# A change to a kernel

A Trainium2 kernel in raw Bass. Each change is traced through the code before it is run; then its result is given, and at the end why.

## The inputs

From the reference program:

~~~python
D_MODEL = 1024
BATCH = 1
SEQ = 256
DEPTH = 2
CONV_DIM = 512
CONV_WIDTH = 3
NSA_HEADS = 8
NSA_GROUPS = 2
HEADS_PER_GROUP = NSA_HEADS // NSA_GROUPS
HEAD_DIM = 64
ROT_DIM = HEAD_DIM // 4
ROPE_THETA = 500000.0
CMP_BLOCK = 32
CMP_STRIDE = 16
CMP_HIDDEN = 256
SLC_BLOCK = 64
N_SELECT = 16
WINDOW = 512
MEM_LEN = 256
MEM_HEADS = 4
MEM_HEAD_DIM = 128
D_FF = 2816
Q_BLOCK = 128
EPS = 1e-6
NEG = -1e30
BIG = 1e30
SPLIT_SIZES = (CONV_DIM, CONV_DIM, CONV_DIM, NSA_HEADS * HEAD_DIM, 6 * NSA_GROUPS * HEAD_DIM, 3 * NSA_HEADS, MEM_HEADS * MEM_HEAD_DIM, 3 * D_MODEL)
MIX_IN = 3 * CONV_DIM + NSA_HEADS * HEAD_DIM + 6 * NSA_GROUPS * HEAD_DIM + 3 * NSA_HEADS + MEM_HEADS * MEM_HEAD_DIM + 3 * D_MODEL
RMS_EPS = 1e-6
SSD_HEAD_DIM = 64
SSD_D_INNER = D_MODEL
SSD_HEADS = SSD_D_INNER // SSD_HEAD_DIM
SSD_GROUPS = 4
SSD_D_STATE = 128
SSD_CONV = 4
SSD_CHUNK = 256
SSD_CONV_DIM = SSD_D_INNER + 2 * SSD_GROUPS * SSD_D_STATE
DIL_HEAD_DIM = 64
DIL_HEADS_PER_GROUP = 8
def setup_inputs(seed=0):
    out = dict(first_inputs(seed))
    for name, value in second_inputs(seed + 1).items():
        if name != "x":
            out[name + "_2"] = value
    return out
def setup_inputs(seed=0):
    import zlib
    import numpy as np
    out = dict(_drawn_inputs(seed))
    spreads = {}
    factors = {'mem_norm': 6.194,
     'cmp_pos_k': 8.0,
     'cmp_k_b1': 31.362,
     'cmp_v_b1': 8.0,
     'even_conv_b_2': 8.0,
     'even_ssd_norm_w_2': 2.826,
     'even_q_norm_2': 8.0,
     'even_k_norm_2': 8.0,
     'odd_norm_w_2': 8.0,
     'odd_q_norm_2': 8.0,
     'odd_k_norm_2': 8.0}
    for name, (base, spread) in spreads.items():
        noise = np.random.default_rng([zlib.crc32(name.encode()), seed]).standard_normal(out[name].shape)
        drawn = base * np.exp(spread * noise) if base else spread * noise
        out[name] = jnp.asarray(drawn.astype(out[name].dtype))
    for name, factor in factors.items():
        out[name] = (out[name] * factor).astype(out[name].dtype)
    return out
~~~

## The kernel

This version passes the check below. Parts that the changes do not touch are left out, as marked.

~~~python
from contextlib import ExitStack
import concourse.bass as bass
import numpy as np
from concourse import mybir
F32 = mybir.dt.float32
F32R = mybir.dt.float32r
I32 = mybir.dt.int32
ALU = mybir.AluOpType
ACT = mybir.ActivationFunctionType
AX = mybir.AxisListType
P = 128
SEQ, NT = 256, 2
D, KD = 1024, 8
DEPTH = 2
FF = 2816
FT = FF // P
# ... lines 17 to 28 left out
CHUNK, SLOTS = 3072, 4
# ... lines 30 to 33 left out
FFN_CHUNKS, A_CHUNKS, B_CHUNKS, C_CHUNKS, D_CHUNKS = FT, 8, 1, 3, 4
# ... lines 35 to 45 left out
LAYER_CHUNKS = AT_FFN2 + FFN_CHUNKS
EVEN_IN, EVEN_OUT = 22, 4
ODD_B, ODD_A, ODD_OUT = 8, 3, 3
AT_EA = DEPTH * LAYER_CHUNKS
AT_EO = AT_EA + EVEN_IN
AT_OB = AT_EO + EVEN_OUT
AT_OA = AT_OB + ODD_B
AT_OO = AT_OA + ODD_A
CHUNKS = AT_OO + ODD_OUT
# ... lines 55 to 61 stand in the diff
U_OUT, U_EO, U_OO = (3 * at for at in (AT_OUT, AT_EO, AT_OO))
N_OUT, N_EO, N_OO = KD, 12, 8
N_BRANCH = 12
N_FFN, N_A, N_B, N_GATE, N_OB, N_OA = 3 * FT, 24, 3, 24, 24, 8
EARLY_GATES = 4
AB_UNITS = [*range(U_A, U_A + N_A), *range(U_B, U_B + N_B)]
# ... lines 68 to 75 stand in the diff
    def tiles(kind, some):
        return [(kind, t) for t in some]
    order = block(0) + tiles("xbc", range(0, 5)) + block(1) + tiles("xbc", range(5, 10)) + block(2)
# ... lines 79 to 83 left out
EVEN_AT = {name: n for n, name in enumerate(EVEN_ORDER)}
N_EVEN = len(EVEN_ORDER)
TAIL_SPLIT = [*range(U_EVEN, U_EVEN + N_EVEN), *range(U_EO, U_EO + N_EO), *range(U_OB, U_OB + N_OB),
# ... lines 87 to 92 left out
assert 3 * LAYER_CHUNKS % HIGHS == 0 and U_B % HIGHS <= HIGHS - N_B
PLACES = 4
def place(u):
    for kind, first, n in (("gate", U_GATE, N_GATE), ("branch", U_BRANCH, N_BRANCH)):
        if first <= u < first + n:
# ... lines 98 to 103 stand in the diff
        return ("ring", u - U_OO - 2) if u - U_OO >= 4 else ("odd_out", u - U_OO)
    return "ring", u % HIGHS
def held_before(u):
# ... lines 107 to 129 stand in the diff
    [n for f in range(CF) for n in (("u", f), ("cg", f), ("bg", f))]
    + [("q", a) for a in range(4)] + [("kslc", 0), ("kwin", 0)]
    + [("kc", 0), ("vc", 0)] + [("qm", h) for h in range(4)]
)
ROPED = [("q", a) for a in range(4)] + [("kslc", 0), ("kwin", 0)]
MIX_UNITS = [("mem", h, 0) for h in range(4)] + [("nsa", a, branch) for a in range(4) for branch in range(2)]
EVEN_UNITS = [("dil", h, 0) for h in range(8)]
ODD_UNITS = [("moba", p, 0) for p in range(MOBA_H // 2)]
# ... lines 138 to 144 left out
def gates_at(s):
    first = EARLY_GATES + 2 * min(s, 8) + max(min(s, len(MIX_UNITS)) - 8, 0)
    return range(first, first + (2 if s < 8 else 1 if s < len(MIX_UNITS) else 0))
class Jobs:
    def __init__(self):
        self.turn = dict.fromkeys(BANKS, 0)
        self.count = [0] * 8
        self.number = {}
    def add(self, ring, *name):
        at = FIRST_BANK[ring] + self.turn[ring] % BANKS[ring]
# ... lines 155 to 159 left out
    def norm(self, name):
        for i in range(NT):
            for half in range(2):
                self.add("T", "norm", name, i, half)
# ... lines 164 to 195 left out
    for kind, at in MIX_TILES:
        j.add("G", kind, at)
    for kind, at in ROPED:
# ... lines 199 to 258 left out
FRONT = Jobs()
FRONT.norm("mem")
LAYER, TAIL = layer_jobs(), tail_jobs()
# ... lines 262 to 276 left out
    at, found = 0, {}
# ... lines 278 to 281 left out
def build(nc, weights, par, par2, const, posts, x_in, mem_in, pos_in, out):
    ctx = ExitStack()
    with ctx:
# ... lines 285 to 293 left out
        full = [sem(f"full{b}") for b in range(8)]
        free = [sem(f"free{b}") for b in range(8)]
        lay = [0]
        class Job:
            def __init__(self, *name, plus=0):
# ... lines 299 to 305 stand in the diff
                eng.wait_ge(self.free, self.round + 1)
            def wait_full(self, eng):
                eng.wait_ge(self.full, self.round + 1)
            def wait_emptied(self, eng):
                eng.wait_ge(self.free, self.round + 2)
# ... lines 311 to 313 left out
        class Split:
            def __init__(self, u, it=0):
# ... lines 316 to 323 stand in the diff
                before, rounds = ((DEPTH * len(LAYER_SPLIT), 0) if tail else
                                  (lay[0] * len(LAYER_SPLIT), lay[0] * (LAYER_CHUNKS // SLOTS)))
                before = before + it * (3 * SLOTS)
                self.slot, part = u // 3 % SLOTS, slice(u % 3 * UNIT, (u % 3 + 1) * UNIT)
                self.arrived = 16 * (rounds + it + (u // 3 // SLOTS + 1))
                self.room = before + (free_at + HIGHS)
                self.count = before + (n + 1)
# ... lines 331 to 337 stand in the diff
            eng.wait_ge(h_room, unit.room)
            eng.activation(unit.high, unit.raw, ACT.Copy).then_inc(h_ready, 1)
        def low_part(eng, u, it=0):
            unit = Split(u, it)
            eng.wait_ge(h_ready, unit.count)
            eng.tensor_tensor(unit.low, unit.raw, unit.high.bitcast(F32), ALU.subtract).then_inc(l_ready, 1)
        def input_low(eng, k, i, half):
            eng.wait_ge(nH_ready, 4 * (k - 1) + (2 * i + half + 1))
            ks = slice(4 * half, 4 * half + 4)
            eng.tensor_tensor(hL[:, i, ks, :], h_whole[:, i, ks, :], hH[:, i, ks, :].bitcast(F32), ALU.subtract)\
                .then_inc(nL_ready[i], 1)
# ... lines 349 to 352 left out
        ring, ring_r = two_names("ring", [P, SLOTS, CHUNK])
# ... lines 354 to 364 left out
        def A2(name):
            return p2[:, par2_at[name][0]:par2_at[name][1]]
        ident = C("ident")
        x = sb("x", [P, NT, D])
        xs, xs_r = two_names("xs", [P, NT, D])
# ... lines 370 to 373 left out
        ss, std, rstd = small[:, 2:4], small[:, 4:6], small[:, 6:8]
# ... lines 375 to 386 left out
        REGION = 22700
        region, region_r = two_names("region", [P, REGION])
# ... lines 389 to 402 left out
        at_y = r1.at
        yconvT, ynsaT, ymemT = r1.take(CF, SEQ), r1.take(4, SEQ), r1.take(4, SEQ)
        hmT = region[:, r1.at - 8 * SEQ:r1.at].rearrange("p (k t) -> p k t", k=KD)
        at_q = r1.at
# ... lines 407 to 412 left out
        at_mk = r1.at
# ... lines 414 to 418 left out
        at_h = r1.at
# ... lines 420 to 451 left out
        H_ring = region_r[:, 0:HIGHS * UNIT]
        highs = [H_ring[:, s * UNIT:(s + 1) * UNIT] for s in range(HIGHS)]
# ... lines 454 to 458 left out
        gate_highs = [region_r[:, at_h:at_h + UNIT], region_r[:, at_h + UNIT:at_h + 2 * UNIT],
                      act_r[:, :, :, :].rearrange("p a b t -> p (a b t)"),
                      region_r[:, at_q:at_q + UNIT]]
        def tiles_of(ap, n):
            return ap.rearrange("p (k t) -> p k t", k=n)
        mergedH = tiles_of(PTs_r[:, :, :].rearrange("p u n -> p (u n)")[:, 0:KD * SEQ], KD)
        mergedL = tiles_of(region_r[:, at_q:at_q + KD * SEQ], KD)
# ... lines 466 to 471 stand in the diff
        even_highs = [region_r[:, at_xtok:at_xtok + UNIT], region_r[:, at_xtok + UNIT:at_xtok + 2 * UNIT],
                      hH_buffer[:, 0:UNIT], hH_buffer[:, UNIT:2 * UNIT], None, None, None,
                      region_r[:, at_yt:at_yt + UNIT], region_r[:, at_yt + UNIT:at_yt + 2 * UNIT]]
        even_highs += [region_r[:, at_qk + n * UNIT:at_qk + (n + 1) * UNIT] for n in (3, 4, 5)]
        oddH = tiles_of(gpost_r[:, :, :].rearrange("p s n -> p (s n)"), KD)
        oddL = tiles_of(region_r[:, at_qk:at_qk + KD * SEQ], KD)
        odd_highs = [region_r[:, at_qk + n * UNIT:at_qk + (n + 1) * UNIT] for n in (3, 4, 5, 2)]
        yH = region_r[:, at_mk:at_mk + 12 * SEQ].rearrange("p (k t) -> p k t", k=12)
        yL = region_r[:, at_y:at_y + 12 * SEQ].rearrange("p (k t) -> p k t", k=12)
        y_whole = region[:, at_y:at_y + 12 * SEQ].rearrange("p (k t) -> p k t", k=12)
        branch_highs = [buffer[:, half * UNIT:(half + 1) * UNIT]
                        for buffer in (hH_buffer, xs_r[:, :, :].rearrange("p i n -> p (i n)")) for half in range(2)]
# ... lines 484 to 489 stand in the diff
        h_room = sem("h_room")
        nH_ready, nL_ready = sem("nH_ready"), [sem(f"nL_ready{i}") for i in range(NT)]
        yH_ready, yL_ready = sem("yH_ready"), sem("yL_ready")
        g_steps = sem("g_steps")
# ... lines 494 to 497 left out
        ident_in, const_in, par_in, par2_in = (sem(n) for n in ("ident_in", "const_in", "par_in", "par2_in"))
        x_here, mem_here, pos_here = sem("x_here"), sem("mem_here"), sem("pos_here")
        x_ready = sem("x_ready")
        std_ready = sem("std_ready")
        root_ready = sem("root_ready")
        xs_ready = sem("xs_ready")
# ... lines 504 to 521 left out
        class Own:
# ... lines 523 to 528 left out
            def settle(self):
                self.eng.wait_ge(self.sem, self.before + lay[0] * self.per_layer + self.n)
# ... lines 531 to 534 left out
        def layers(eng, body, counter=None):
# ... lines 536 to 547 left out
        def repeat(eng, n, body):
            with eng.Fori(0, n) as index:
                body(index)
# ... lines 551 to 584 left out
        def _(sp):
            lay[0] = 0
            first = P + 1
            sp.dma_start(rope_out[:, 0, :].bitcast(I32), pos_in[0].partition_broadcast(P)).then_inc(pos_here, 16)
            sp.dma_start(cst[:, 0:first], const[:, 0:first]).then_inc(ident_in, 16)
# ... lines 590 to 592 left out
            for s in range(SLOTS):
                sp.dma_start(ring[:, s, :], weights[s]).then_inc(w_full[s], 16)
            sp.dma_start(cst[:, first:], const[:, first:]).then_inc(const_in, 16)
            sp.dma_start(p2[:, :], par2).then_inc(par2_in, 16)
            def round_of_slots(r):
                for s in range(SLOTS):
                    sp.wait_ge(w_used[s], r + (s == LAST_SLOT))
                    sp.dma_start(ring[:, s, :], weights[r * SLOTS + s]).then_inc(w_full[s], 16)
# ... lines 601 to 603 left out
            for i in range(NT):
                for half in range(2):
                    Job("odd_out", 2 * i + half).wait_emptied(sp)
# ... lines 607 to 609 left out
        def _(pool):
            lay[0] = 0
            def norm_low(k):
                for half in range(2):
                    input_low(pool, k, 0, half)
            def lows(units):
                for u in units:
                    low_part(pool, u)
            lows(range(U_FFN1, U_FFN1 + AHEAD))
            def body():
                for j, slot in enumerate((0, 1, 0)):
                    norm_low(1 + j + 3 * lay[0])
                    if j == 2:
                        low_part(pool, U_FFN2 + AHEAD_2)
                    pool.wait_ge(x_ready, 2 + 6 * lay[0] + (2 if j == 2 else 0))
                    pool.dma_start(gpost[:, slot, :], posts[3 * lay[0] + j].partition_broadcast(P))\
                        .then_inc(gp_full[slot], 16)
                    if j == 1:
                        pool.wait_ge(l_ready, Split(U_GATE).count - 1)
# ... lines 629 to 636 stand in the diff
            norm_low(8)
        @block.tensor
        def _(pe):
            lay[0] = 0
            used = []
            def mm(bank, lhsT, rhs, start, stop, signal=None):
                ins = pe.matmul(bank, lhsT, rhs, start=start, stop=stop)
                if signal is not None:
                    ins.then_inc(signal, 1)
                elif used:
                    ins.then_inc(used.pop(0), 1)
            def turn(bank, tile, signal=None):
                ins = pe.transpose(bank, tile, ident)
                if signal is not None:
                    ins.then_inc(signal, 1)
                elif used:
                    ins.then_inc(used.pop(0), 1)
# ... lines 654 to 660 left out
            def norm(name, k, tiles=range(NT)):
                for i in tiles:
                    pe.wait_ge(xs_ready, NT * k + i + 1)
                    for half in range(2):
                        job = Job("norm", name, i, half)
                        job.wait_empty(pe)
                        for kk in range(4):
                            f = 4 * half + kk
                            turn(job.bank[:, kk * P:(kk + 1) * P], xs[:, i, f * P:(f + 1) * P],
                                 job.full if kk == 3 else None)
# ... lines 671 to 680 left out
            def products(out, lhs, rhs, start, stop, signal=None):
                pairs = ((0, 0), (0, 1), (1, 0))
                for n, (a, b) in enumerate(pairs):
                    mm(out, lhs[a], rhs[b], start and n == 0, stop and n == 2, signal if n == 2 else None)
            def split_tile(job, half, u, signal, it=0):
                unit = Split(u, it)
                to = job.bank[:, half * SEQ:(half + 1) * SEQ].rearrange("p (i t) -> p i t", i=NT)
                pe.wait_ge(h_ready, unit.count)
# ... lines 689 to 692 left out
                pe.wait_ge(l_ready, unit.count)
# ... lines 694 to 700 left out
            def ffn(f, k):
# ... lines 702 to 705 left out
                outs = [Job(("ffn_out", f), j) for j in range(4)]
                def up(t, it=0):
                    job = Job("ff", f, t, plus=2 * it)
                    job.wait_empty(pe)
                    ua, ub = at + (3 * t - 1 if t else 0), at + (3 * t if t else 1)
                    split_tile(job, 0, ua, h_room, it)
                    if ua % 3 == 2:
                        used.append(w_used[ua // 3 % SLOTS])
                    split_tile(job, 1, ub, job.full, it)
                    used.append(h_room)
                def down(t, it=0, first=False, last=False):
                    Job("ff", f, t, plus=2 * it).wait_emptied(pe)
                    u = at + (3 * t + 4 if t < FT - 1 else 3 * t + 2)
                    unit = Split(u, it)
                    pe.wait_ge(l_ready, unit.count)
                    for j, out_job in enumerate(outs):
                        i, half = j // 2, j % 2
                        if first:
                            out_job.wait_empty(pe)
                        products(out_job.bank, [g[:, t % 2, i * P:(i + 1) * P] for g in (gH, gL)],
                                 [w[:, half * 512:(half + 1) * 512] for w in (unit.high, unit.low)],
                                 first, last, out_job.full if last else h_room if j == 3 else None)
                    if last:
                        used.extend((w_used[u // 3 % SLOTS], h_room))
                both = [Job("ff", f, i) for i in range(NT)]
                def rows(i, some):
                    for kk in some:
                        unit = Split(at + kk // 2)
                        if i == 0:
                            pe.wait_ge(l_ready, unit.count)
# ... lines 736 to 752 left out
                def first_down(i):
                    Job("gT", i).wait_emptied(pe)
                    unit = Split(at + 4)
                    pe.wait_ge(l_ready, unit.count)
                    for half in range(2):
                        outs[2 * i + half].wait_empty(pe)
                        products(outs[2 * i + half].bank, [g[:, 0, i * P:(i + 1) * P] for g in (gH, gL)],
                                 [w[:, half * 512:(half + 1) * 512] for w in (unit.high, unit.low)],
                                 True, False, h_room if i and half else None)
                if f == 0:
                    up(0)
                    up(1)
                    down(0, first=True)
                else:
                    rows(0, range(KD))
                    norm(("ffn", f), k, [1])
                    rows(1, range(0, 4))
                    turned(0)
                    rows(1, range(4, KD))
# ... lines 772 to 783 stand in the diff
                    jobs = [Job("S", tag, s, b) for b in range(2)]
                    for job in jobs:
                        job.wait_empty(pe)
                    for n in range(NT):
                        for b, job in enumerate(jobs):
                            mm(job.bank[:, n * P:P + n * SEQ], q_of(s, b)[:, n * P:(n + 1) * P],
                               k_of(s, b)[:, 0:(n + 1) * P], True, True, job.full if n else None)
# ... lines 791 to 825 left out
                def branch_outputs(s):
# ... lines 827 to 842 left out
                    for n, (o, v, p, first) in enumerate(todo):
                        last = n == len(todo) - 1
# ... lines 845 to 884 left out
            def mixer(k):
# ... lines 886 to 910 left out
                def rotated():
                    if turn_next:
# ... lines 913 to 916 left out
                        pe.matmul(job.bank[:, 0:SEQ], C("rotate"), rope_in[:, ROPED.index((kind, at)), :],
                                  start=True, stop=True).then_inc(job.full, 1)
# ... lines 919 to 925 left out
                pe.wait_ge(l_ready, Split(U_B + N_B - 1).count)
# ... lines 927 to 1016 left out
                for m in range(KD):
                    for b in range(3):
# ... lines 1019 to 1024 left out
                        pe.wait_ge(l_ready, unit.count)
# ... lines 1026 to 1043 left out
            def project_rows(name, first, k, parts, before, i, some):
                jobs = [Job(name, 2 * i + half) for half in range(2)]
                for n in some:
                    unit = Split(first + n)
                    if i == 0:
                        before(n)
                        pe.wait_ge(l_ready, unit.count)
# ... lines 1051 to 1061 left out
            def token_block(name, c, u, last, weave=lambda j: None):
                jobs = [Job(name, c, i) for i in range(NT)]
                for kk in range(KD):
                    unit = Split(u + kk // 2)
                    if kk % 2 == 0:
                        pe.wait_ge(l_ready, unit.count)
# ... lines 1068 to 1093 left out
            def body():
# ... lines 1095 to 1110 left out
            def first_rows(i, some):
                for kk in some:
                    u = even_unit("eb", 0, kk // 2)
                    unit, job = Split(u), Job("eb", 0, i)
                    if i == 0:
                        pe.wait_ge(l_ready, unit.count)
# ... lines 1117 to 1139 left out
            pe.wait_ge(l_ready, unit.count)
# ... lines 1141 to 1185 left out
            def last_rows(n):
                u = even_unit("eb", 10, n)
                unit = Split(u)
                pe.wait_ge(l_ready, unit.count)
# ... lines 1190 to 1201 left out
            outs = [Job("scan", j) for j in range(4)]
            for n in range(9):
# ... lines 1204 to 1214 left out
                if n >= 1:
                    pe.wait_ge(decay_done, n)
                    for hh in range(2):
# ... lines 1218 to 1223 left out
                        last = h % 8 == 7
# ... lines 1225 to 1268 left out
            last = len(ODD_UNITS) - 1
# ... lines 1270 to 1291 left out
        def _(act_):
            lay[0] = 0
            own = Own(act_, sem("act_own"), ACT_OWN)
            def table(func):
                own(act_.activation(small[:, 15:16], eps4, func))
            def norm(k, source=x, after=None, tiles=range(NT)):
                for i in tiles:
                    if after is not None:
                        for half in range(2):
                            Job(after, 2 * i + half).wait_emptied(act_)
                    elif source is x:
                        act_.wait_ge(x_ready, NT * (k - 1) + i + 1)
                    own(act_.activation(junk, source[:, i, :], ACT.Square, accum_out=ss[:, i:i + 1]))
                    own.settle()
                    act_.activation(std[:, i:i + 1], ss[:, i:i + 1], ACT.Sqrt, bias=eps, scale=1.0 / D)\
                        .then_inc(std_ready, 1)
            def scale_first(n):
                act_.wait_ge(root_ready, n)
                act_.activation(xs[:, 0, :], x[:, 0, :], ACT.Copy, scale=rstd[:, 0:1]).then_inc(xs_ready, 1)
            def post(name, weight, tiles=range(NT)):
                for i in tiles:
                    for half in range(2):
                        Job(name, 2 * i + half).wait_full(act_)
                    y = psum[:, 4 + 2 * i:6 + 2 * i, :].rearrange("p b n -> p (b n)")
                    own(act_.activation(junk, y, ACT.Square, accum_out=pss[:, i:i + 1]))
                    own.settle()
                    act_.activation(pstd[:, i:i + 1], pss[:, i:i + 1], ACT.Sqrt, bias=eps if weight == 1.0 else eps4,
                                    scale=1.0 / (D * weight**2))\
                        .then_inc(post_std, 1)
            def split(first, lo, hi):
                for u in range(first + lo, first + hi):
                    high_part(act_, u)
            def norm_parts(name, tiles=range(NT)):
                for i in tiles:
                    for half in range(2):
                        Job("norm", name, i, half).wait_emptied(act_)
                        act_.activation(hH[:, i, 4 * half:4 * half + 4, :],
                                        h_whole[:, i, 4 * half:4 * half + 4, :], ACT.Copy).then_inc(nH_ready, 1)
            def ffn(f, k):
                if f == 0:
                    norm_parts(("ffn", f))
                first = U_FFN2 if f else U_FFN1
                split(first, AHEAD_2 + 1 if f else AHEAD, HIGHS)
                table(ACT.Silu)
                def silu(t, it=0):
                    job = Job("ff", f, t, plus=2 * it)
                    job.wait_full(act_)
                    act_.activation(sil[:, t % 2, :], job.bank[:, 0:SEQ], ACT.Silu).then_inc(sil_ready, 1)
                def body(it):
                    for c in range(SLOTS):
# ... lines 1342 to 1358 stand in the diff
            def attention(tag, units, extra=None):
                base = unit_base(tag)
                def exps(s):
# ... lines 1362 to 1365 left out
                    for n, ((a, b), c) in enumerate(todo):
# ... lines 1367 to 1371 left out
                def evacuate(s, branches):
                    kind = units[s][0]
                    for b in branches:
                        job = Job("PT", tag, s, b)
                        if b == 0 and s >= 2:
                            before, a, branch = units[s - 2]
# ... lines 1378 to 1393 left out
            def mixer(k):
# ... lines 1395 to 1513 left out
                for u in OUT_UNITS[5:]:
                    high_part(act_, u)
                split(U_FFN2, 0, AHEAD_2)
                for i in range(NT):
                    post("mixed", 1.0, [i])
                    if i == 1:
                        split(U_FFN2, AHEAD_2, AHEAD_2 + 1)
                    norm(k + 1, tiles=[i])
                    norm_parts(("ffn", 1), [i])
            act_.wait_ge(x_ready, 2)
            table(ACT.Sqrt)
            act_.wait_ge(mem_here, 16)
            norm(0, xs)
            act_.activation(small[:, 14:15], eps, ACT.Copy).then_inc(h_room, HIGHS - 1)
            act_.wait_ge(xs_ready, NT)
            act_.wait_ge(x_here, 16)
            norm(1)
            split(U_FFN1, 0, AHEAD)
            def body():
                ffn(0, 1 + 3 * lay[0])
# ... lines 1534 to 1541 stand in the diff
                highs_done[0] = max(highs_done[0], n)
            def convolved(t):
                act_.wait_ge(conv_done, t + 2)
                act_.activation(xbcT[:, t, :], cv[:, t % 2, :], ACT.Silu, bias=A2("cb")[:, t:t + 1])\
# ... lines 1546 to 1550 left out
            def tiles_convolved(some):
                for t in some:
                    highs_to(EVEN_AT["xbc", t] + HIGHS)
# ... lines 1554 to 1557 left out
            def block_copied(c, turned=((), (), (), ()), root_at=None):
                for j in range(4):
                    if j == root_at:
                        qk_root(1, 0, DIL_H)
                    highs_to(EVEN_AT["eb", c, j] + HIGHS)
                    for n in turned[j]:
                        qk, f = divmod(2 * n, 12)
                        job = Job("qkT", "dil", n)
                        copy(job, QK[:, qk, :, f * P:(f + 2) * P].rearrange("p i (t c) -> p t i c", t=2),
                             job.bank.rearrange("p (t i c) -> p t i c", t=2, i=NT), scale=A2(("qs_dil", "ks_dil")[qk]))
                for i in range(NT):
                    job = Job("eb", c, i)
                    if c < 6:
                        copy(job, QK[:, c // 3, i, c % 3 * 512:(c % 3 + 1) * 512], job.bank)
                    elif c < 9:
# ... lines 1573 to 1580 stand in the diff
            act_.wait_ge(gains_ready, 1)
            block_copied(0)
            tiles_convolved(range(0, 5))
# ... lines 1584 to 1598 left out
            own(act_.activation(neg_a, A2("alog"), ACT.Exp))
# ... lines 1600 to 1656 left out
            norm(8, after="even_out", tiles=[0])
            split(U_OB, 0, AHEAD)
            norm(8, after="even_out", tiles=[1])
# ... lines 1660 to 1696 left out
        def _(dve):
            lay[0] = 0
            own = Own(dve, sem("dve_own"), DVE_OWN)
            def scaled(i, k, source=x):
                dve.wait_ge(std_ready, NT * k + i + 1)
# ... lines 1702 to 1705 left out
            def norm(name, k, gain, dst=None, scale=None, tiles=range(NT)):
                def turned(i, half):
                    job = Job("norm", name, i, half)
                    job.wait_full(dve)
                    if dst is None:
                        to = h_whole[:, i, 4 * half:4 * half + 4, :]
                    else:
                        to = dst[:, 4 * half:4 * half + 4, i * P:(i + 1) * P]
                    tiles = job.bank.rearrange("p (k t) -> p k t", k=4)
                    if gain is None:
                        ins = dve.tensor_copy(to, tiles)
                    else:
                        ins = dve.tensor_tensor(to, tiles, bc(gain[:, 4 * half:4 * half + 4], 2, P), ALU.mult)
                    ins.then_inc(job.free, 1)
                if 0 in tiles:
                    turned(0, 0)
                    if scale == "early":
                        scaled(1, k)
                    turned(0, 1)
                    if scale == "late":
                        scaled(1, k)
                if 1 in tiles:
                    turned(1, 0)
                    turned(1, 1)
                if dst is None and 1 in tiles:
                    input_low(dve, k, 1, 0)
                    input_low(dve, k, 1, 1)
            def split(first, lo, hi):
                for u in range(first + lo, first + hi):
                    low_part(dve, u)
            def post(name, p, slot, loads, tiles=range(NT), root_of=None):
                dve.wait_ge(gp_full[slot], 16 * loads)
                for i in tiles:
                    dve.wait_ge(post_std, NT * p + i + 1)
                    own(dve.reciprocal(prstd[:, i:i + 1], pstd[:, i:i + 1]))
                    own.settle()
                    jobs = [Job(name, 2 * i + half) for half in range(2)]
                    for half, job in enumerate(jobs):
# ... lines 1744 to 1755 stand in the diff
                first = U_FFN2 if f else U_FFN1
                ahead = AHEAD_2 + 1 if f else AHEAD
                dve.wait_ge(l_ready, Split(first + ahead).count - 1)
                split(first, ahead, HIGHS)
                if f == 0:
                    dve.tensor_tensor(hmT, memT, bc(A("gmem"), 2, SEQ), ALU.mult).then_inc(hm_ready, 1)
                def gated(t, it=0):
                    job = Job("ff", f, t, plus=2 * it)
# ... lines 1764 to 1774 stand in the diff
                    dve.wait_ge(sil_ready, lay[0] * (2 * FT) + (f * FT + i) + 1)
                    dve.tensor_tensor(gT[:, i, :], sil[:, i, :], job.bank[:, SEQ:2 * SEQ], ALU.mult).then_inc(job.free, 1)
                def first_parts(i):
                    job = Job("gT", i)
                    before = lay[0] * (2 * FT) + (f * FT + i)
                    cols = slice(i * P, (i + 1) * P)
                    job.wait_full(dve)
                    for t in range(2):
                        dve.tensor_copy(gH[:, t, cols], job.bank[:, t * P:(t + 1) * P]).then_inc(g_steps, 1)
                    dve.wait_ge(g_steps, 2 * before + 2)
                    dve.tensor_tensor(gL[:, :, cols], job.bank[:, 0:SEQ].rearrange("p (t n) -> p t n", t=2),
                                      gH[:, :, cols].bitcast(F32), ALU.subtract).then_inc(job.free, 1)
                def lows(c, it):
                    for n in range(3):
                        low_part(dve, first + HIGHS + 3 * c + n, it)
                if f == 0:
                    def body(it):
                        for c in range(SLOTS):
                            gated(c, it)
                            lows(c, it)
                    repeat(dve, (FT - 2) // SLOTS, body)
                    gated(FT - 2)
                    gated(FT - 1)
                else:
                    def body(it):
                        for c in range(SLOTS):
                            lows(c, it)
                            gated(2 + c, it)
# ... lines 1803 to 1809 stand in the diff
                    kind = units[s][0]
                    S_, m = scores_of(kind, s), mx3[:, s % 2, :]
                    n = SCORE_BUFFERS
                    if s >= n:
                        Job("PT", tag, s - n, BRANCHES[units[s - n][0]] - 1).wait_full(dve)
                    for b in range(BRANCHES[kind]):
# ... lines 1816 to 1827 left out
                        for i, ((o, n), c) in enumerate(zip(to, at)):
# ... lines 1829 to 1875 left out
            def mixer(k, p):
# ... lines 1877 to 1958 left out
                dve.tensor_tensor(flat_cs, flat_cs, bc(cstat[:, 0, :], 2, NCMP), ALU.subtract).then_inc(cmp_sub, 1)
# ... lines 1960 to 1988 left out
                def lows(s):
                    if s - 1 in Y_STEPS:
                        branch_low(Y_STEPS.index(s - 1))
# ... lines 1992 to 2000 left out
                for m in range(KD):
                    for b in range(3):
                        if (m, b) == (6, 1):
                            dve.wait_ge(l_ready, Split(U_OUT).count - 1)
# ... lines 2005 to 2063 left out
            norm("mem", 0, None, memT)
# ... lines 2065 to 2068 left out
            def body():
                own.settle()
                own(dve.tensor_copy(pl[:, :], pars[:, lay[0] * n_par:(lay[0] + 1) * n_par]))
                own.settle()
                ffn(0, 1 + 3 * lay[0], A("g1"))
# ... lines 2074 to 2092 stand in the diff
            for name in ("qs_dil", "ks_dil", "qs_moba", "ks_moba"):
                for half in range(2):
                    own(dve.memset(A2(name)[half * HD:half * HD + 2 * ROT, :], 1.0))
            own.settle()
            dve.memset(small[:, 52:53], 0.0).then_inc(gains_ready, 1)
            for t in range(16):
                lows_to(EVEN_AT["xbc", t] + 4)
                w = A2("cw")[:, 4 * t:4 * t + 4]
# ... lines 2101 to 2269 left out
            def even_out(unit, job, rows):
# ... lines 2271 to 2307 left out
            def turned_states(n):
# ... lines 2309 to 2311 left out
                dve.tensor_tensor(even_mixedT[:, 4 * half:4 * half + 4, i * P:(i + 1) * P],
                                  job.bank.rearrange("p (k t) -> p k t", k=4),
                                  bc(A2("gssd")[:, 4 * half:4 * half + 4], 2, P), ALU.mult).then_inc(job.free, 1)
            def states_low(n):
# ... lines 2316 to 2318 left out
                dve.tensor_tensor(evenL[:, some, cols], even_mixedT[:, some, cols], evenH[:, some, cols].bitcast(F32),
                                  ALU.subtract).then_inc(eL_ready, 1)
# ... lines 2321 to 2344 left out
            for j in (0, 1):
                Job("even_out", j).wait_emptied(dve)
            scaled(0, 8)
            residual("even_out", [2, 3])
            for j in (2, 3):
                Job("even_out", j).wait_emptied(dve)
# ... lines 2351 to 2362 left out
            dve.wait_ge(l_ready, Split(U_OB + AHEAD).count - 1)
# ... lines 2364 to 2366 left out
            def odd_out(unit, job, rows):
# ... lines 2368 to 2426 left out
        at = 0
# ... lines 2428 to 2453 left out
    tiles = [mtile(w, o * CONV + f * P) for f in range(CF) for o in (0, 2, 1)]
# ... lines 2455 to 2550 left out
~~~

## The check

Each version is built for the chip and then run in the instruction-level simulator with its race detector on. The run must end, and the outputs must be finite and agree with the reference within bounds. A version can fail by a data race, a semaphore race, a deadlock, NaN or inf, wrong values, a read of memory that it has not written, or a refusal by the build. The simulator fills memory that was never written with NaN and refuses most reads of bytes that still belong to an earlier tile.

## Change 1, to the kernel above

~~~diff
--- before.py
+++ after.py
@@ -55,7 +55,7 @@
 LAST_SLOT = (LAYER_CHUNKS - 1) % SLOTS
 assert LAYER_CHUNKS % SLOTS == 0 and CHUNKS % SLOTS == 0
 UNIT, HIGHS = CHUNK // 3, 6
-AHEAD, AHEAD_2 = 2, 3
+AHEAD, AHEAD_2, AHEAD_E = 2, 3, 3
 U_FFN1, U_A, U_B, U_GATE = (3 * at for at in (AT_FFN1, AT_A, AT_B, AT_GATE))
 U_BRANCH, U_FFN2 = 3 * AT_BRANCH, 3 * AT_FFN2
 U_EVEN, U_OB, U_OA = (3 * at for at in (AT_EA, AT_OB, AT_OA))
@@ -68,8 +68,11 @@
 GATE_UNITS = [*range(U_GATE, U_GATE + N_GATE)]
 BRANCH_UNITS = [*range(U_BRANCH, U_BRANCH + N_BRANCH)]
 OUT_UNITS = [*range(U_OUT, U_OUT + N_OUT)]
+LATE = [3 * t + (4 if t < FT - 1 else 2) for t in range(FT - 5, FT)]
+HELD = [U_FFN2 + u for u in LATE[:3]]
 LAYER_SPLIT = [*range(U_FFN1, U_FFN1 + N_FFN), *AB_UNITS, *GATE_UNITS, *BRANCH_UNITS, *OUT_UNITS,
                *range(U_FFN2, U_FFN2 + N_FFN)]
+LAYER_USED = [u for u in LAYER_SPLIT if u - U_FFN2 not in LATE] + [U_FFN2 + u for u in LATE]
 def even_order():
     def block(c):
         return [("eb", c, j) for j in range(4)]
@@ -98,6 +101,8 @@
             return kind, (u - first) % PLACES
     if U_OUT <= u < U_OUT + N_OUT:
         return "out", u - U_OUT
+    if u in HELD:
+        return "held", HELD.index(u)
     if U_EO <= u < U_EO + N_EO:
         return ("ring", u - U_EO - 4) if 4 <= u - U_EO < 7 else ("even_out", u - U_EO)
     if U_OO <= u < U_OO + N_OO:
@@ -107,23 +112,26 @@
     kind, at = place(u)
     if kind == "out":
         return GATE_UNITS[-1] if at < 3 else BRANCH_UNITS[-1]
+    if kind == "held":
+        return OUT_UNITS[-1]
     if kind == "even_out":
         return U_EVEN if at < 2 else U_EVEN + N_EVEN - 1
     if kind == "odd_out":
         return U_OB + N_OB - 1
     return None
-def occupants(units, before):
-    last = {place(u): n for n, u in zip(range(-HIGHS, 0), before)}
+def occupants(units, used, before):
+    turn = {u: n for n, u in enumerate(used)}
+    last = {place(u): n - len(before) for n, u in enumerate(before) if place(u)[0] == "ring"}
     free_at = []
-    for n, u in enumerate(units):
+    for u in units:
         if place(u) not in last:
             held = held_before(u)
-            last[place(u)] = units.index(u - place(u)[1]) - 1 if held is None else units.index(held)
-        free_at.append(last[place(u)] + 1)
-        last[place(u)] = n
+            last[place(u)] = turn[units[units.index(u - place(u)[1]) - 1] if held is None else held]
+        free_at.append(max(last[place(u)] + 1, 1 - HIGHS))
+        last[place(u)] = turn[u]
     return free_at
-LAYER_ROOM = occupants(LAYER_SPLIT, LAYER_SPLIT[-HIGHS:])
-TAIL_ROOM = occupants(TAIL_SPLIT, LAYER_SPLIT[-HIGHS:])
+LAYER_ROOM = occupants(LAYER_SPLIT, LAYER_USED, LAYER_USED)
+TAIL_ROOM = occupants(TAIL_SPLIT, TAIL_SPLIT, LAYER_USED)
 BANKS = {"G": 2, "T": 2, "Y": 4}
 FIRST_BANK = {"G": 0, "T": 2, "Y": 4}
 MIX_TILES = (
@@ -299,7 +307,8 @@
                 part = FRONT if name in FRONT.number else LAYER if name in LAYER.number else TAIL
                 self.at, n = part.number[name]
                 self.bank = psum[:, self.at, :]
-                before = 0 if part is FRONT else lay[0] * LAYER.count[self.at] + FRONT.count[self.at]
+                layers_done = DEPTH if part is TAIL else lay[0]
+                before = 0 if part is FRONT else layers_done * LAYER.count[self.at] + FRONT.count[self.at]
                 self.round = before + n + plus
                 self.full, self.free = full[self.at], free[self.at]
             def wait_empty(self, eng):
@@ -316,8 +325,9 @@
                 tail = u >= U_EVEN
                 table, room = (TAIL_SPLIT, TAIL_ROOM) if tail else (LAYER_SPLIT, LAYER_ROOM)
                 if not tail and u >= 3 * LAYER_CHUNKS:
-                    n = len(LAYER_SPLIT) + table.index(u - 3 * LAYER_CHUNKS)
-                    free_at = n - HIGHS + 1
+                    n = table.index(u - 3 * LAYER_CHUNKS)
+                    free_at = len(LAYER_SPLIT) + room[n]
+                    n += len(LAYER_SPLIT)
                 else:
                     n = table.index(u)
                     free_at = room[n]
@@ -331,7 +341,13 @@
                 self.raw, self.low = ring[:, self.slot, part], ring_r[:, self.slot, part]
                 kind, at = place(u)
                 self.high = {"ring": highs, "gate": gate_highs, "branch": branch_highs, "out": out_highs,
-                             "even_out": even_highs, "odd_out": odd_highs}[kind][at]
+                             "even_out": even_highs, "odd_out": odd_highs, "held": held_highs}[kind][at]
+                if kind == "held":
+                    self.low = held_lows[at]
+        def next_unit():
+            return U_EVEN if lay[0] == DEPTH - 1 else 3 * LAYER_CHUNKS
+        def next_ahead():
+            return AHEAD_E if lay[0] == DEPTH - 1 else AHEAD
         def high_part(eng, u, it=0):
             unit = Split(u, it)
             eng.wait_ge(w_full[unit.slot], unit.arrived)
@@ -466,6 +482,9 @@
         out_highs = [gate_highs[0], gate_highs[1], gate_highs[2]]
         out_highs += [region_r[:, at_y + n * UNIT:at_y + (n + 1) * UNIT] for n in range(3)]
         out_highs += [region_r[:, at_mk + n * UNIT:at_mk + (n + 1) * UNIT] for n in range(2)]
+        held_highs = [region_r[:, a:a + UNIT] for a in (at_h, at_h + UNIT, at_mk)]
+        held_lows = [region_r[:, a:a + UNIT] for a in (at_mk + UNIT, at_y, at_q)]
+        g_late = region_r[:, at_q + 6 * SEQ:at_q + 12 * SEQ].rearrange("p (t h c) -> p t h c", t=3, h=2)
         at_qk, at_yt, at_xtok = 24 * SEQ, 17408, 19456
         evenH = tiles_of(region_r[:, at_qk:at_qk + 12 * SEQ], 12)
         evenL = tiles_of(region_r[:, 12 * SEQ:24 * SEQ], 12)
@@ -484,6 +503,10 @@
         Y_GROUPS = [(0, 4), (8, 12), (4, 5), (5, 6), (6, 7), (7, 8)]
         g_parts = region_r[:, at_g:at_g + 4 * SEQ].rearrange("p (h c t) -> p h c t", h=2, c=2)
         gH, gL = g_parts[:, 0], g_parts[:, 1]
+        def gated_parts(f, t):
+            if f and t >= FT - 3:
+                return g_late[:, t - (FT - 3), 0], g_late[:, t - (FT - 3), 1]
+            return gH[:, t % 2], gL[:, t % 2]
         w_full = [sem(f"w_full{s}") for s in range(SLOTS)]
         w_used = [sem(f"w_used{s}") for s in range(SLOTS)]
         h_ready, l_ready = sem("h_ready"), sem("l_ready")
@@ -629,8 +652,8 @@
                         lows(GATE_UNITS + BRANCH_UNITS)
                         pool.wait_ge(l_ready, Split(U_FFN2).count - 1)
                         lows(range(U_FFN2, U_FFN2 + AHEAD_2))
-                pool.wait_ge(l_ready, Split(3 * LAYER_CHUNKS).count - 1)
-                lows(range(3 * LAYER_CHUNKS, 3 * LAYER_CHUNKS + AHEAD))
+                pool.wait_ge(l_ready, Split(next_unit()).count - 1)
+                lows(range(next_unit(), next_unit() + next_ahead()))
             layers(pool, body)
             pool.wait_ge(l_ready, Split(U_OB).count - 1)
             lows(range(U_OB, U_OB + AHEAD))
@@ -772,12 +795,33 @@
                     first_down(0)
                     turned(1)
                     first_down(1)
+                def down_rows(t, i):
+                    unit = Split(at + (3 * t + 4 if t < FT - 1 else 3 * t + 2))
+                    if i == 0:
+                        Job("ff", f, t).wait_emptied(pe)
+                        pe.wait_ge(l_ready, unit.count)
+                    last = t == FT - 1
+                    for half in range(2):
+                        out_job = outs[2 * i + half]
+                        products(out_job.bank, [g[:, i * P:(i + 1) * P] for g in gated_parts(f, t)],
+                                 [w[:, half * 512:(half + 1) * 512] for w in (unit.high, unit.low)],
+                                 False, last, out_job.full if last else h_room if i and half else None)
                 def body(it):
                     for c in range(SLOTS):
                         up(2 + c, it)
                         down(1 + c, it)
-                repeat(pe, (FT - 2) // SLOTS, body)
-                down(FT - 1, last=True)
+                if f == 0:
+                    repeat(pe, (FT - 2) // SLOTS, body)
+                    down(FT - 1, last=True)
+                else:
+                    repeat(pe, (FT - 2) // SLOTS - 1, body)
+                    for t in range(FT - 4, FT):
+                        up(t)
+                        down_rows(t - 1, 0)
+                    down_rows(FT - 1, 0)
+                    for t in range(FT - 5, FT):
+                        down_rows(t, 1)
+                    used.extend((w_used[(at + LATE[-1]) // 3 % SLOTS], h_room))
             def attention(tag, units, q_of, k_of, v_of, extra=None, before=None):
                 base = unit_base(tag)
                 def pair_scores(s):
@@ -1342,17 +1386,30 @@
                         silu(c, it)
                         for n in range(3):
                             high_part(act_, first + HIGHS + 3 * c + n, it)
-                repeat(act_, (FT - 2) // SLOTS, body)
+                if f == 0:
+                    repeat(act_, (FT - 2) // SLOTS, body)
+                else:
+                    repeat(act_, (FT - 2) // SLOTS - 1, body)
+                    for t in range(FT - 6, FT - 2):
+                        silu(t)
+                        for n in range(3):
+                            high_part(act_, first + HIGHS + 3 * t + n)
                 silu(FT - 2)
                 silu(FT - 1)
                 table(ACT.Sqrt)
-                if f == 1:
-                    split(3 * LAYER_CHUNKS, 0, AHEAD)
-                post(("ffn_out", f), 0.5)
-                if f == 1:
-                    norm(k + 1, tiles=[0])
-                    scale_first(lay[0] + 1)
-                    norm(k + 1, tiles=[1])
+                if f == 0:
+                    post(("ffn_out", f), 0.5)
+                    return
+                split(next_unit(), 0, next_ahead())
+                post(("ffn_out", f), 0.5, [0])
+                norm(k + 1, tiles=[0])
+                scale_first(lay[0] + 1)
+                post(("ffn_out", f), 0.5, [1])
+                if lay[0] == DEPTH - 1:
+                    act_.wait_ge(par2_in, 16)
+                    norm_parts("even", [0])
+                    split(U_EVEN, AHEAD_E, HIGHS - 1)
+                norm(k + 1, tiles=[1])
             def copy(job, dst, src, func=ACT.Copy, **kw):
                 job.wait_full(act_)
                 act_.activation(dst, src, func, **kw).then_inc(job.free, 1)
@@ -1534,8 +1591,7 @@
                 mixer(2 + 3 * lay[0])
                 ffn(1, 3 + 3 * lay[0])
             layers(act_, body, own)
-            act_.wait_ge(par2_in, 16)
-            highs_done = [AHEAD]
+            highs_done = [HIGHS - 1]
             def highs_to(n):
                 for u in TAIL_SPLIT[highs_done[0]:min(n, N_EVEN)]:
                     high_part(act_, u)
@@ -1573,8 +1629,6 @@
                         copy(job, V[:, i, (c - 6) * 512:(c - 5) * 512], job.bank)
                     else:
                         copy(job, Z[:, i, (c - 9) * 512:(c - 8) * 512], job.bank)
-            norm_parts("even", [0])
-            highs_to(HIGHS - 1)
             norm_parts("even", [1])
             highs_to(HIGHS)
             act_.wait_ge(conv_done, 1)
@@ -1744,12 +1798,12 @@
                         cols = slice(half * 512, (half + 1) * 512)
                         dve.scalar_tensor_tensor(xs[:, i, cols], job.bank, prstd[:, i:i + 1], gpost[:, slot, cols],
                                                  ALU.mult, ALU.mult).then_inc(job.free, 1)
-                    if i == 1 and root_of is not None:
-                        dve.wait_ge(std_ready, NT * root_of + 1)
-                        dve.reciprocal(rstd[:, 0:1], std[:, 0:1]).then_inc(root_ready, 1)
                     for job in jobs:
                         job.wait_emptied(dve)
                     dve.tensor_tensor(x[:, i, :], x[:, i, :], xs[:, i, :], ALU.add).then_inc(x_ready, 1)
+                    if i == 0 and root_of is not None:
+                        dve.wait_ge(std_ready, NT * root_of + 1)
+                        dve.reciprocal(rstd[:, 0:1], std[:, 0:1]).then_inc(root_ready, 1)
             def ffn(f, k, gain):
                 if f == 0:
                     norm(("ffn", f), k, gain, scale="early")
@@ -1764,11 +1818,12 @@
                     before = lay[0] * (2 * FT) + it * SLOTS + (f * FT + t)
                     dve.wait_ge(sil_ready, before + 1)
                     g = gT[:, t % 2, :]
+                    high, low = gated_parts(f, t)
                     dve.tensor_tensor(g, sil[:, t % 2, :], job.bank[:, SEQ:2 * SEQ], ALU.mult).then_inc(g_steps, 1)
                     dve.wait_ge(g_steps, 2 * before + 1)
-                    dve.tensor_copy(gH[:, t % 2, :], g).then_inc(g_steps, 1)
+                    dve.tensor_copy(high, g).then_inc(g_steps, 1)
                     dve.wait_ge(g_steps, 2 * before + 2)
-                    dve.tensor_tensor(gL[:, t % 2, :], g, gH[:, t % 2, :].bitcast(F32), ALU.subtract)\
+                    dve.tensor_tensor(low, g, high.bitcast(F32), ALU.subtract)\
                         .then_inc(job.free, 1)
                 def first_gated(i):
                     job = Job("ff", f, i)
@@ -1803,7 +1858,11 @@
                     for i in range(NT):
                         first_gated(i)
                         first_parts(i)
-                    repeat(dve, (FT - 2) // SLOTS, body)
+                    repeat(dve, (FT - 2) // SLOTS - 1, body)
+                    for t in range(FT - 4, FT):
+                        for n in range(3):
+                            low_part(dve, first + HIGHS + 3 * (t - 2) + n)
+                        gated(t)
             def attention(tag, units, evacuate, extra=None):
                 base = unit_base(tag)
                 def front(s):
@@ -2074,19 +2133,21 @@
                 post(("ffn_out", 0), 3 * lay[0], 0, 2 * lay[0] + 1)
                 mixer(2 + 3 * lay[0], 3 * lay[0] + 1)
                 ffn(1, 3 + 3 * lay[0], A("g2"))
-                post(("ffn_out", 1), 3 * lay[0] + 2, 0, 2 * lay[0] + 2, root_of=4 + 3 * lay[0])
+                post(("ffn_out", 1), 3 * lay[0] + 2, 0, 2 * lay[0] + 2, [0], root_of=4 + 3 * lay[0])
+                if lay[0] == DEPTH - 1:
+                    dve.wait_ge(par2_in, 16)
+                    norm("even", 7, A2("ge"), tiles=[0])
+                    for half in range(2):
+                        input_low(dve, 7, 0, half)
+                post(("ffn_out", 1), 3 * lay[0] + 2, 0, 2 * lay[0] + 2, [1])
             layers(dve, body, own)
-            dve.wait_ge(par2_in, 16)
-            lows_done = [AHEAD]
+            lows_done = [AHEAD_E]
             def lows_to(n):
                 for u in TAIL_SPLIT[lows_done[0]:min(n, N_EVEN)]:
                     low_part(dve, u)
                 lows_done[0] = max(lows_done[0], n)
-            norm("even", 7, A2("ge"), tiles=[0])
-            for half in range(2):
-                input_low(dve, 7, 0, half)
             scaled(1, 7)
-            dve.wait_ge(l_ready, Split(U_EVEN + AHEAD).count - 1)
+            dve.wait_ge(l_ready, Split(U_EVEN + AHEAD_E).count - 1)
             lows_to(HIGHS - 1)
             norm("even", 7, A2("ge"), tiles=[1])
             dve.memset(xp[:, :, 0:3], 0.0).then_inc(conv_done, 1)
~~~

### Trace

1. The hunks, in order.
- `AHEAD_E = 3`.
- `LATE`, `HELD`, `LAYER_USED`: a use order that differs from the split order.
- `place` and `held_before` gain kind "held"; `occupants` counts in use order, with floor `1 - HIGHS`.
- `Job`: tail jobs take `DEPTH` as layers done.
- `Split`: next-layer room from the table; held highs and lows; `next_unit`, `next_ahead`.
- New views `held_highs`, `held_lows`, `g_late`; `gated_parts`.
- Pool: the lows of the next unit.
- PE: FFN2's last five downs become row passes (PSUM banks 4 to 7, `h_room`, `w_used`).
- ACT: unrolled end of FFN2; post and norm by row; last-layer even parts.
- DVE: `root_of` moves to row 0; `gated` uses `gated_parts`; unrolled end; even norm row 0 moves into the last body.

2. Constants. FT = 22, so `LATE` = 55, 58, 61, 64, 65 and `HELD` is FFN2 units 55, 58, 61. `up(t)` uses 3t-1 and 3t; down t uses 3t+4, and 65 for t = 21. Use order at the end is ..., 54, 56, 57, 59, 60, 62, 63, 55, 58, 61, 64, 65. Relative to the FFN2 start, 56 has turn 55, 59 has 57, 60 has 58, 63 has 60, 55 has 61, 65 has 65.

3. PE trips. `repeat(pe, 4, body)` gives up 2..17 and down 1..16. The Python loop gives up(18), rows(17,0), up(19), rows(18,0), up(20), rows(19,0), up(21), rows(20,0); then rows(21,0), then rows 17..21 with i = 1. Every down occurs once per row. ACT: the loop covers silu 0..15 and highs 6..53; the unrolled part silu 16..19 and highs 54..65; then silu 20, 21. DVE: lows to 53 and gated 2..17 in the loop, then lows 54..65 and gated 18..21. No unit is missed or doubled.

4. Can `h_room` deadlock? It starts at 5, PE's `used` begins with an `h_room` entry that adds one more, and `room = free_at + HIGHS`, so an occupant with turn n demands n+1 uses.
- High 59 (ring 5, occupant 53) needs 54 uses. The last is unit 53 of up(18), signalled directly. That needs low 53 and gated(16), both issued without high 59.
- High 62 (occupant 56) needs 56: unit 56 of up(19), signalled directly. That needs low 56 and gated(17); high 56 was issued after silu(16).
- High 63 (occupant 57) needs 57: unit 57 of up(19), popped in rows(18,0), which needs low 58 and gated(18); high 58 was issued after silu(17).
- High 64 follows 52, long used.
- High 65 (occupant 59) needs 58: unit 59 of up(20), signalled directly. That needs low 59 and gated(18), available after silu(18).

No cycle appears.

5. Do increments agree with the turns? Rows with i = 1 and half = 1 signal `h_room` for 55, 58, 61, 64; 65 comes from `used.extend(...)`. That is 66 for FFN2, in `LAYER_USED` order.

6. Is a weight chunk released while a held unit still needs it? up(19) queues `w_used` for chunk 18 (54, 55, 56) before rows(17,1). The low of 55 lies in `held_lows[0]`, so only its raw is at stake. `split_tile` waits `l_ready` for 56, and DVE makes lows in order, so low 55 has completed, and its high before that. The same holds for 58 under 59 and 61 under 62. Chunk 21 (63, 64, 65) is released only after the final row.

7. Next-layer rings. Last ring users are slot 0: 60, 1: 49, 2: 62, 3: 63, 4: 64, 5: 65. Free values are -5, -5, -5, -5, -1, 0. Units 0..2 thus demand L-5 uses in total, meaning 63 has been used, popped in rows(20,0). ACT's `split(next_unit(), 0, next_ahead())` stands before post of row 0, while PE reaches rows(17,1) without ACT's post, so it proceeds. Units 0..2 all lie in chunk 0, freed early.

8. Last layer. `split(U_EVEN, AHEAD_E, HIGHS - 1)` takes units 3 and 4; unit 4 (free -1) needs all uses but the last, whose entry is left in `used`. Who pops it? `turn` pops for kk below 3. `norm_parts("even", [0])` waits for even row 0 to be emptied, so transposes have run and popped both entries. Those transposes need `xs_ready`, given by `scale_first` before post row 1. The loop is open.

9. DVE against ACT in that layer. DVE: post row 0, root, even norm row 0, `input_low`, post row 1. `input_low` needs `nH_ready` from ACT's `norm_parts`, which follows ACT's post of row 1. That post needs banks 6 and 7 full, given by PE before its even transposes. ACT's `norm(k + 1, tiles=[1])` needs `x_ready` from DVE's second post. Both engines advance.

10. Root move. The reciprocal waits `std_ready`, which ACT gives after `x_ready` of row 0, so the add has finished reading `xs[:, 0]` before `scale_first` overwrites it. Row 1's post touches only `xs[:, 1]`.

11. `gH` reuse. Down 17 and 18 stay in `gH[:, 1]` and `gH[:, 0]` until row 1; gated 19..21 go to `g_late`. gated(18) writes slot 0 after up(18), which PE completes after down(16). `gT` and `sil` are reused under the same bank rounds as before. No overwrite.

12. New memory. `g_late` is 3·2·256 = 1536 columns from `at_q + 1536`; `held_lows[2]` ends at `at_q + 1024`. `held_highs` equal out_highs 0, 1, 6; held lows 0 and 1 equal out_highs 7 and 3. High 55 waits for `OUT_UNITS[-1]` to be used, and lows wait `h_ready`, so earlier PE reads are over. `hmT` starts at `at_y + 1024`, past `held_lows[1]`. The lines placing `at_mk`, `at_h` and `at_g` are left out, so separation of `g_late` from `at_mk`, and of `at_g` from the held buffers, is not shown.

13. PSUM. While ACT and DVE read banks 4 and 5 for row 0, PE writes 6 and 7. The Trainium skill's PSUM page makes a collision a matter of bank and quadrant, so these separate. Row 1 closes with `out_job.full`.

14. Tail counts. `highs_done = [5]` follows 3 + 2 highs. Pool makes three lows, DVE waits for them, then makes two. `layers_done = DEPTH` gives tail jobs called inside the last body the round they have after it.

15. `lay[0] == DEPTH - 1` needs a Python integer in the last pass. The body of `layers` is left out; a register index there would break the branch. Nothing printed shows that.

16. Weighing: no fault follows from the printed lines. The riskiest new access is the early release of ring chunks 18..20 under held units; `pe.wait_ge(l_ready, unit.count)` in `split_tile` closes it. Unseen placement and `layers` leave some doubt. The forecast is a pass.

Verdict before the run: it passes the check (chance of passing: 75 in 100).

### Result

The version passed the check.

## Why change 1 passed

A near version failed with a data race:

~~~text
RaceCondition: Single-core race (core 0)
WRITE(xs) without proper synchronization with prior op WRITE(xs) which is DVE instruction #1304, but this WRITE is only synchronized with DVE instructions through #1303.
Prior Instruction I-14499 : DVE TensorTensor wait:S[full2]>=26 out=[dt.float32@xs_set:[[2048, 128], [1, 512]]] in=[dt.float32@psum_set+1024:[[4096, 128], [1, 512]], dt.float32@p2_set:[[412, 128], [1, 4], [0, 128]]] op=AluOpType.mult  update:S[free2]++1
[cut]
~~~

From that version to this one:

~~~diff
--- before.py
+++ after.py
@@ -308,5 +308,6 @@
                 self.at, n = part.number[name]
                 self.bank = psum[:, self.at, :]
-                before = 0 if part is FRONT else lay[0] * LAYER.count[self.at] + FRONT.count[self.at]
+                layers_done = DEPTH if part is TAIL else lay[0]
+                before = 0 if part is FRONT else layers_done * LAYER.count[self.at] + FRONT.count[self.at]
                 self.round = before + n + plus
                 self.full, self.free = full[self.at], free[self.at]
~~~

The change moves `norm("even", 7, A2("ge"), tiles=[0])` and `norm_parts("even", [0])` into the last layer's body, while `lay[0]` is still `DEPTH - 1`. A tail job's semaphore values must count all layers. The near version used `lay[0] * LAYER.count[self.at]`, one layer's count per bank too low there, so waits such as `job.wait_full(dve)` could be met by an earlier job.

The message fits. Its DVE TensorTensor waits on `full2`, reads bank 2 and four broadcast columns of `p2`, and writes 512 columns of `xs`: this is the even norm's first half, so `h_whole` appears to share `xs` (that line is left out). The other write is cut. Likely it is `scale_first`, which writes `xs[:, 0, :]` after `root_ready`; the reciprocal that raises `root_ready` comes just before the norm, which suits "only synchronized with DVE instructions through #1303". With the right count, the DVE waits for PE's transposes, which wait for `xs_ready` from `scale_first`.

`layers_done = DEPTH if part is TAIL else lay[0]` keeps it right. The rule comes from the code: a wait value must count every earlier round of its bank. The kernel before the change called these jobs after `layers(...)`, which protected them, assuming `lay[0]` was `DEPTH` by then. A simulator pass settles nothing about the chip.

The trace in hindsight. The forecast was right. Step 14 names the deciding line, "`layers_done = DEPTH` gives tail jobs called inside the last body the round they have after it", but does not follow what a lower round would let through. Step 16 ranks the release of ring chunks 18 to 20 as the riskiest access, which the near version's failure does not concern. Recounted, the 54, 56, 57 and 58 uses in step 4, the free values -5, -1 and 0 in step 7 and the 1536 columns in step 12 hold. Step 12's placement and step 15's `layers` rested on left-out lines; the simulator found no conflict in either. Step 8 also leans on the left-out PE call of the even norm.

To carry over. When work that follows a loop is moved into the loop's last pass, recompute every semaphore value that depends on the loop counter, since a value one pass too low lets a wait be met by an earlier round.
